# A change to a kernel

A Trainium2 kernel in raw Bass. Each change is traced through the code before it is run; then its result is given, and at the end why.

## The inputs

From the reference program:

~~~python
D_MODEL = 1024
BATCH = 1
SEQ = 256
DEPTH = 2
ATTN_HEADS = 8
HEAD_DIM = 64
ATTN_WIDTH = ATTN_HEADS * HEAD_DIM
LRU_BLOCKS = 8
LRU_BLOCK_W = 64
LRU_WIDTH = LRU_BLOCKS * LRU_BLOCK_W
MIX_WIDTH = ATTN_WIDTH + LRU_WIDTH
IN_COLS = 3 * ATTN_WIDTH + 2 * LRU_WIDTH
DILATED_PAIRS = ((128, 1), (512, 4), (2048, 16))
Q_BLOCK = 128
ROT_DIM = HEAD_DIM // 4
ROPE_THETA = 500000.0
ATTN_SCALE = 1.0 / math.sqrt(HEAD_DIM)
NEG_INF = -1e30
CONV_W = 4
LRU_C = 8.0
D_FF = 3584
N_EXPERTS = 8
TOP_K = 2
N_DENSE = (DEPTH + 1) // 2
N_MOE = DEPTH // 2
RMS_EPS = 1e-6
kernel_name = "hymba_dilated_rglru_moe_trunk"
_drawn_inputs = setup_inputs
def setup_inputs(seed: int = 0) -> dict:
    key = jax.random.key(seed)
    ks = jax.random.split(key, 26)
    f32 = jnp.float32
    def nrm(k, shape, fan_in):
        return jax.random.normal(k, shape, f32) * (fan_in ** -0.5)
    def gain(k, shape):
        return 1.0 + 0.02 * jax.random.normal(k, shape, f32)
    x = jax.random.normal(ks[0], (BATCH, SEQ, D_MODEL), f32)
    offset = jax.random.randint(ks[1], (BATCH, 1), 0, 4096, dtype=jnp.int32)
    positions = (offset + jnp.arange(SEQ, dtype=jnp.int32)[None, :]).astype(jnp.int32)
    u = jax.random.uniform(ks[2], (DEPTH, LRU_WIDTH), f32, 0.9, 0.999)
    a0 = u ** (1.0 / LRU_C)
    lru_lambda = jnp.log(a0) - jnp.log1p(-a0)
    return {
        "x": x,
        "positions": positions,
        "pre_mix_g": gain(ks[3], (DEPTH, D_MODEL)),
        "w_in": nrm(ks[4], (DEPTH, D_MODEL, IN_COLS), D_MODEL),
        "conv_w": nrm(ks[5], (DEPTH, CONV_W, LRU_WIDTH), CONV_W),
        "conv_b": 0.02 * jax.random.normal(ks[6], (DEPTH, LRU_WIDTH), f32),
        "w_rgate": nrm(ks[7], (DEPTH, LRU_BLOCKS, LRU_BLOCK_W, LRU_BLOCK_W), LRU_BLOCK_W),
        "b_rgate": 0.02 * jax.random.normal(ks[8], (DEPTH, LRU_WIDTH), f32),
        "w_igate": nrm(ks[9], (DEPTH, LRU_BLOCKS, LRU_BLOCK_W, LRU_BLOCK_W), LRU_BLOCK_W),
        "b_igate": 0.02 * jax.random.normal(ks[10], (DEPTH, LRU_WIDTH), f32),
        "lru_lambda": lru_lambda,
        "attn_out_g": gain(ks[11], (DEPTH, ATTN_WIDTH)),
        "lru_out_g": gain(ks[12], (DEPTH, LRU_WIDTH)),
        "w_out": nrm(ks[13], (DEPTH, MIX_WIDTH, D_MODEL), MIX_WIDTH),
        "post_mix_g": gain(ks[14], (DEPTH, D_MODEL)),
        "pre_ffn_g": gain(ks[15], (DEPTH, D_MODEL)),
        "post_ffn_g": gain(ks[16], (DEPTH, D_MODEL)),
        "dense_w_gate": nrm(ks[17], (N_DENSE, D_MODEL, D_FF), D_MODEL),
        "dense_w_up": nrm(ks[18], (N_DENSE, D_MODEL, D_FF), D_MODEL),
        "dense_w_down": nrm(ks[19], (N_DENSE, D_FF, D_MODEL), D_FF),
        "router_w": nrm(ks[20], (N_MOE, D_MODEL, N_EXPERTS), D_MODEL),
        "moe_w_gate": nrm(ks[21], (N_MOE, N_EXPERTS, D_MODEL, D_FF), D_MODEL),
        "moe_w_up": nrm(ks[22], (N_MOE, N_EXPERTS, D_MODEL, D_FF), D_MODEL),
        "moe_w_down": nrm(ks[23], (N_MOE, N_EXPERTS, D_FF, D_MODEL), D_FF),
    }
def setup_inputs(seed=0):
    import zlib
    import numpy as np
    out = dict(_drawn_inputs(seed))
    spreads = {}
    factors = {'b_rgate': 8.0, 'b_igate': 8.0}
    for name, (base, spread) in spreads.items():
        noise = np.random.default_rng([zlib.crc32(name.encode()), seed]).standard_normal(out[name].shape)
        drawn = base * np.exp(spread * noise) if base else spread * noise
        out[name] = __import__('jax').numpy.asarray(drawn.astype(out[name].dtype))
    for name, factor in factors.items():
        out[name] = (out[name] * factor).astype(out[name].dtype)
    return out
~~~

## The kernel

This version passes the check below. Parts that the changes do not touch are left out, as marked.

~~~python
from contextlib import ExitStack
import math
import numpy as np
import concourse.bass as bass
from concourse import mybir
F32 = mybir.dt.float32
F32R = mybir.dt.float32r
I32 = mybir.dt.int32
ALU = mybir.AluOpType
ACT = mybir.ActivationFunctionType
AX_X = mybir.AxisListType.X
P = 128
T = 256
TT = T // P
D = 1024
DK = D // P
LAYERS = 2
HEADS, DH = 8, 64
AW = HEADS * DH
LW = 512
LJ = LW // P
ROT = DH // 4
HALF = ROT // 2
TAPS = 4
FF = 3584
EXPERTS = 8
EPS = 1e-6
NEG = -1e30
SCALE = 1.0 / math.sqrt(DH)
UCOLS = 2048
HCOLS = UCOLS // 2
RING = 7
AHEAD = 7
FC = UCOLS // DK
NCH = FF // FC
FPC = FC // P
EC = 512
ENC = FF // EC
ETC = EC // P
C = 128
NCHUNK = -(-T // C)
NCAND = (NCHUNK - 1) * EXPERTS
NEXTRA = (2 * T - 1) // C
NITEM = EXPERTS + NEXTRA
assert NCHUNK == 2
IN_ORDER = [6, 7, 8, 9, 0, 1, 2, 3, 4, 5]
OUT_ORDER = [2, 3, 0, 1]
def dense_units():
    order = [("gate", 0), ("up", 0)]
    for c in range(1, NCH):
        order += [("gate", c), ("up", c), ("down", c - 1)]
    return order + [("down", NCH - 1)]
def expert_units():
    def two(kind, c):
        return [(kind, c, 0), (kind, c, 1)]
    order = two("gate", 0) + two("up", 0)
    for c in range(1, ENC):
        order += two("gate", c) + two("up", c) + two("down", c - 1)
    return order + two("down", ENC - 1)
DENSE_UNITS = dense_units()
EXPERT_UNITS = expert_units()
NEU = len(EXPERT_UNITS)
PRE = []
# ... lines 64 to 68 left out
NPRE = len(PRE)
assert NEU % RING == 0 and (2 * NEU) % AHEAD == 0
PRE_AT = {u: n for n, u in enumerate(PRE)}
PARAM_COLS = [("conv_w", LAYERS * LJ * TAPS),
# ... lines 73 to 75 left out
CONST_COLS = [("ident", P), ("tri", P), ("iota", P), ("mask", T), ("inv_freq", HALF),
              ("first", EXPERTS), ("chunk0", NCAND), ("cand_e", NCAND), ("nth", NEXTRA),
              ("row0", EXPERTS), ("row_gap", EXPERTS), ("last", EXPERTS)]
def columns(table):
    at, out = 0, {}
    for name, n in table:
        out[name] = (at, at + n)
        at += n
    return out, at
PAR, NPAR = columns(PARAM_COLS)
CON, NCON = columns(CONST_COLS)
# ... lines 87 to 89 left out
    def put(name, v):
        a, b = CON[name]
        c[:, a:b] = v
# ... lines 93 to 108 left out
PRE_MIX, ATTN, POST_MIX, PRE_FFN, POST_FFN = range(5)
def stat(layer, which, tt):
    return (layer * 5 + which) * TT + tt
def build(nc, x, positions, consts, params, gains, gate_blocks, in_units, out_units,
          dense_gate, dense_up, dense_down, moe_gate, moe_up, moe_down, out):
    with ExitStack() as ctx:
        def sb(name, shape, dt=F32):
            return ctx.enter_context(nc.sbuf_tensor(name, shape, dt))
        def sem(name):
            return ctx.enter_context(nc.semaphore(name))
# ... lines 119 to 159 left out
        cand = sb("cand", [P, 3, NCAND])
        is_cand = sb("is_cand", [P, NEXTRA, NCAND])
        cand_work = sb("cand_work", [P, NEXTRA, NCAND])
        row_gap = sb("row_gap", [P, EXPERTS])
        last_off = sb("last_off", [P, EXPERTS])
        row_at = sb("row_at", [P, EXPERTS])
        last_gate = sb("last_gate", [P, 3, TT])
        row_f = sb("row_f", [P, TT, EXPERTS])
        dest_f = sb("dest_f", [P, 2, TT])
        dest_i = sb("dest_i", [P, 2, TT], I32)
        pair_gate = sb("pair_gate", [P, 2, TT])
        u_pad = sb("u_pad", [P, LJ, T + TAPS - 1])
        extra_f = sb("extra_f", [P, 1 + NEXTRA])
        extra_i = sb("extra_i", [P, 1 + NEXTRA], I32)
        def flat(t):
            return t[:, :, :].rearrange("p a b -> p (a b)")
        v_at = hn[:, :, 0:AW]
        o_at = hn[:, :, AW:2 * AW]
        rot = flat(lru_g)[:, 0:4 * 2 * HEADS * HALF].rearrange("p (a h d) -> p a h d", a=4, d=HALF)
        masked = flat(lru_d)[:, 0:6 * P].rearrange("p (a c) -> p a c", a=2)
        probs = flat(lru_g)[:, 0:6 * P].rearrange("p (a c) -> p a c", a=2)
        probsT = flat(lru_a)[:, 0:6 * P].rearrange("p (a c) -> p a c", a=2)
        junk = flat(lru_b)
        logitsT = flat(lru_g)[:, 0:T]
        silu = flat(lru_a).rearrange("p (a c) -> p a c", a=2)
        prod = flat(lru_b).rearrange("p (a c) -> p a c", a=2)
        ye = flat(lru_d)
        pick = flat(lru_g)[:, 0:TT * C].rearrange("p (t c) -> p t c", t=TT)
        pick_g = flat(lru_g)[:, TT * C:2 * TT * C].rearrange("p (t c) -> p t c", t=TT)
        pick_gT = flat(lru_g)[:, 2 * TT * C:2 * TT * C + T]
        rows_in = hn[:, 0, :]
        y_pair = [qk, hn]
        q_hi, k_hi = act_hi, act_lo
        q_lo, k_lo = hT_lo[:, 0:LJ, :], hT_hi[:, 0:LJ, :]
        psum = ctx.enter_context(nc.psum_tensor("psum", [P, 8, 512], F32))
        ps = [psum[:, i, :] for i in range(8)]
        NORM_BANKS = (0, 1, 6, 7)
        def cc(name, a=None, b=None):
            lo, hi = CON[name]
            return con[:, lo + (a or 0):(lo + b) if b is not None else hi]
        def pc(name, i):
            lo, _ = PAR[name]
            return par[:, lo + i:lo + i + 1]
        ident = cc("ident")
        x_loaded = [sem(f"x_loaded{i}") for i in range(TT)]
        consts_loaded = sem("consts_loaded")
        params_loaded = sem("params_loaded")
        pos_loaded = sem("pos_loaded")
        pre_gain_loaded = sem("pre_gain_loaded")
        gain_loaded = sem("gain_loaded")
        blocks_loaded = [sem(f"blocks_loaded{i}") for i in range(2)]
        unit_loaded = [sem(f"unit_loaded{i}") for i in range(RING)]
        hi_ready = sem("hi_ready")
        lo_ready = sem("lo_ready")
        half_done = sem("half_done")
        cleared = sem("cleared")
        sumsq_ready = sem("sumsq_ready")
        half_sq = sem("half_sq")
        pool_chain = sem("pool_chain")
        rstd_ready = sem("rstd_ready")
        hn_ready = sem("hn_ready")
        norm_tr = sem("norm_tr")
        hT_hi_ready = sem("hT_hi_ready")
        hT_ready = sem("hT_ready")
        angles_ready = sem("angles_ready")
        cs_ready = sem("cs_ready")
        explam_ready = sem("explam_ready")
        sp_ready = sem("sp_ready")
        rw_hi_ready = sem("rw_hi_ready")
        u_evac = sem("u_evac")
        conv_ready = sem("conv_ready")
        gelu_ready = sem("gelu_ready")
        gates_mm = sem("gates_mm")
# ... lines 233 to 296 left out
        x_rows = nc.dram_tensor("x_rows", ((NITEM + 1) * C, D), F32, kind="Internal").ap()
        y_rows = nc.dram_tensor("y_rows", (NITEM * C, D), F32, kind="Internal").ap()
# ... lines 299 to 302 left out
        def _(sync):
# ... lines 304 to 308 left out
            source = {"gate": dense_gate, "up": dense_up, "down": dense_down}
            for n, (kind, layer, i) in enumerate(PRE):
                if n >= RING:
                    sync.wait_ge(lo_ready, 2 * (n - RING + 1))
# ... lines 313 to 320 left out
            def item_loads(item, expert, final=False):
                for n, (kind, c, i) in enumerate(EXPERT_UNITS):
                    sync.wait_ge(lo_ready, item * (2 * NEU) + 2 * (NPRE + n - RING + 1))
                    sync.dma_start(ring[:, (NPRE + n) % RING, :],
                                   source_e[kind][expert, 2 * c + i]).then_inc(unit_loaded[(NPRE + n) % RING], 16)
                    if (kind, c, i) == ("gate", 4, 0) and not final:
                        sync.wait_ge(scattered, 16 * 2 * TT)
                        sync.wait_ge(gathered, item * 2 + 2)
                        sync.dma_start(rows_in, x_items[item + 1]).then_inc(rows_loaded, 16)
# ... lines 330 to 338 left out
            for tt in range(TT):
                for half, ready in enumerate((x_half, x_updated)):
                    d = slice(half * 512, (half + 1) * 512)
                    sync.wait_ge(ready, TT * (2 * LAYERS - 1) + tt + 1)
# ... lines 343 to 345 left out
        def _(pool):
            pool.memset(mhalf[:, :], -0.5).then_inc(pool_chain, 1)
            n = 1
            for layer in range(LAYERS):
                for which in (PRE_MIX, ATTN, POST_MIX, PRE_FFN, POST_FFN):
                    width = AW if which == ATTN else D
                    for tt in range(TT):
                        r = stat(layer, which, tt)
                        offset = EPS
                        if which == PRE_FFN or (layer, which) == (1, PRE_MIX):
                            pool.wait_ge(half_sq, TT * (2 * layer + (which == PRE_FFN) - 1) + tt + 1)
                            pool.tensor_scalar(ms_a[:, r:r + 1], ssq_a[:, r:r + 1], 1.0 / width, EPS,
                                               ALU.mult, ALU.add).then_inc(pool_chain, 1)
# ... lines 359 to 366 left out
                        pool.tensor_tensor(rstd[:, r:r + 1], ms[:, r:r + 1], mhalf[:, :],
                                           ALU.pow).then_inc(rstd_ready, 1)
                    if (layer, which) == (0, PRE_FFN):
                        pool.memset(flat(lru_g), 0.0).then_inc(rows_zero, 1)
                    if (layer, which) == (1, PRE_FFN):
                        pool.wait_ge(y_stored, 32)
                        pool.wait_ge(dest_ready, 1)
# ... lines 374 to 385 left out
        @block.tensor
        def _(pe):
            def product(dst, stationary, moving, start, stop):
                s_hi, s_lo = stationary
                m_hi, m_lo = moving
                pe.matmul(dst, s_hi, m_hi, start=start, stop=False)
                pe.matmul(dst, s_hi, m_lo, start=False, stop=False)
                return pe.matmul(dst, s_lo, m_hi, start=False, stop=stop)
            def warm(n, bank):
                for _ in range(n):
                    pe.matmul(ps[bank], ones[:, :], ones[:, :].unsqueeze(1).to_broadcast([P, 4, P]),
                              start=True, stop=True)
            def half_at(h):
                return w_hi[:, h % AHEAD, :], w_lo[:, h % AHEAD, :]
            def cols(w, lo, n, width):
                return lambda k: tuple(v[:, k * width + lo:k * width + lo + n] for v in w)
            def hT(k, a=0, b=T):
                return hT_hi[:, k, a:b], hT_lo[:, k, a:b]
            def norm_transposes(layer, which):
                n = 2 * layer + (which == PRE_FFN)
                if n == 0:
                    pe.wait_ge(cleared, 1)
                warm(5, 0)
                if n == 0:
                    pe.wait_ge(consts_loaded, 16)
                for tt in range(TT):
                    if n > 0 and tt == 1:
                        warm(1, 2)
                    for s in range(2):
                        pe.wait_ge(hn_ready, 2 * (TT * n + tt) + s + 1)
                        for k in range(4):
                            mm = pe.transpose(ps[NORM_BANKS[2 * tt + s]][:, k * P:(k + 1) * P],
                                              hn[:, tt, (4 * s + k) * P:(4 * s + k + 1) * P], ident)
                        mm.then_inc(norm_tr, 1)
                warm(1 + (n == 0), 2)
            def norm_wait(layer, which, s):
                pe.wait_ge(hT_ready, 4 * (2 * layer + (which == PRE_FFN)) + 3 + s)
            def channels(n, bank, layer=None):
                for s in range(2):
                    if layer is not None:
                        norm_wait(layer, PRE_MIX, s)
                    pe.wait_ge(lo_ready, 2 * n + s + 1)
                    for j in range(2):
                        w = cols(half_at(2 * n + s), j * P, P, FC)
                        for k in range(4):
                            mm = product(ps[bank + j][:, 0:T], w(k), hT(4 * s + k),
                                         start=(s == 0 and k == 0), stop=(s == 1 and k == 3))
                    mm.then_inc(half_done, 1)
            def tokens(n, bank, i, halves=(0, 1)):
                for s in halves:
                    pe.wait_ge(lo_ready, 2 * n + s + 1)
                    w = cols(half_at(2 * n + s), 0, EC, EC)
                    for tt in range(TT):
                        for k in range(2):
                            kk = 4 * i + 2 * s + k
                            mm = product(ps[bank + tt], hT(kk, tt * P, (tt + 1) * P), w(k),
                                         start=(kk == 0), stop=(kk == DK - 1))
                    mm.then_inc(half_done, 1)
            def last_rows(n, stationary):
                pe.wait_ge(lo_ready, 2 * n + 2)
                for tt in range(TT):
                    for s in range(2):
                        for half in range(2):
                            w = cols(half_at(2 * n + s), half * 512, 512, D)(0)
                            mm = product(ps[2 + 2 * tt + half], stationary(s, tt), w, start=False, stop=(s == 1))
                        if tt == TT - 1:
                            mm.then_inc(half_done, 1)
                    if tt == 0:
                        mm.then_inc(tile0_done, 1)
            def mixer(layer):
                first = PRE_AT[("in", layer, 0)]
                norm_transposes(layer, PRE_MIX)
                channels(first, 0, layer)
# ... lines 459 to 493 left out
                def scores(h):
                    if h >= 2:
                        pe.wait_ge(masked_ready, HEADS * layer + h - 1)
                    lo = (h % 2) * DH
                    def q(a, b):
                        return q_hi[lo:lo + DH, h // 2, a:b], q_lo[lo:lo + DH, h // 2, a:b]
                    def k(a, b):
                        return k_hi[lo:lo + DH, h // 2, a:b], k_lo[lo:lo + DH, h // 2, a:b]
                    product(ps[h % 2][:, 0:P], q(0, P), k(0, P), start=True, stop=True)
                    product(ps[h % 2][:, P:3 * P], q(P, T), k(0, T), start=True, stop=True).then_inc(scores_ready, 1)
                def turn(h):
                    pe.wait_ge(probs_ready, HEADS * layer + h + 1)
                    if h >= 2:
                        pe.wait_ge(probsT_ready, HEADS * layer + h - 1)
                    for b in range(3):
                        mm = pe.transpose(ps[4 + h % 2][:, b * P:(b + 1) * P], probs[:, h % 2, b * P:(b + 1) * P], ident)
                    mm.then_inc(probs_tr, 1)
                def weigh(h):
                    pe.wait_ge(probsT_ready, HEADS * layer + h + 1)
                    if h == 0:
                        pe.wait_ge(v_evac, layer + 1)
                    d = slice(h * DH, (h + 1) * DH)
                    pT = probsT[:, h % 2, :]
                    pe.matmul(ps[6][:, d], pT[:, 0:P], v_at[:, 0, d], start=True, stop=True)
                    pe.matmul(ps[7][:, d], pT[:, P:2 * P], v_at[:, 0, d], start=True, stop=False)
                    pe.matmul(ps[7][:, d], pT[:, 2 * P:3 * P], v_at[:, 1, d],
                              start=False, stop=True).then_inc(pv_done, 1)
# ... lines 521 to 527 left out
                def project(n, s, k):
                    pe.wait_ge(lo_ready, 2 * n + s + 1)
                    for tt in range(TT):
                        for half in range(2):
                            w = cols(half_at(2 * n + s), half * 512, 512, D)(0)
                            mm = product(ps[2 + 2 * tt + half], hT(k, tt * P, (tt + 1) * P), w,
                                         start=(k == LJ), stop=False)
                    mm.then_inc(half_done, 1)
# ... lines 536 to 551 left out
            def dense():
                norm_transposes(0, PRE_FFN)
                for n, (kind, c) in enumerate(DENSE_UNITS):
                    n += PRE_AT[("gate", 0, 0)]
                    bank = (0, 6)[c % 2]
                    if kind == "gate" and c >= 2:
                        pe.wait_ge(prod_ready, c - 1)
                    if kind == "down":
# ... lines 560 to 565 left out
                    for s in range(2):
                        if (kind, c) == ("gate", 0):
                            norm_wait(0, PRE_FFN, s)
                        pe.wait_ge(lo_ready, 2 * n + s + 1)
                        if kind == "down":
                            f = FPC * (c % 2) + s
                            for tt in range(TT):
                                a = (act_hi[:, f, tt * P:(tt + 1) * P], act_lo[:, f, tt * P:(tt + 1) * P])
                                for half in range(2):
                                    w = cols(half_at(2 * n + s), half * 512, 512, D)(0)
                                    mm = product(ps[2 + 2 * tt + half], a, w, start=(c == 0 and s == 0),
                                                 stop=False)
                        else:
                            at = T * (kind == "up")
                            for f in range(FPC):
                                w = cols(half_at(2 * n + s), f * P, P, FC)
                                for k in range(4):
                                    mm = product(ps[bank + f][:, at:at + T], w(k), hT(4 * s + k),
                                                 start=(s == 0 and k == 0), stop=(s == 1 and k == 3))
                        mm.then_inc(half_done, 1)
            mixer(0)
            dense()
            mixer(1)
            norm_transposes(1, PRE_FFN)
            for k in range(DK):
                if k % 4 == 0:
                    norm_wait(1, PRE_FFN, k // 4)
                mm = product(ps[4][0:EXPERTS, 0:T], (rw_hi[:, k, :], rw_lo[:, k, :]), hT(k),
                             start=(k == 0), stop=(k == DK - 1))
# ... lines 595 to 608 left out
            def gather(b, bank):
                for k in range(4):
                    for tt in range(TT):
                        mm = pe.matmul(ps[bank][:, k * C:(k + 1) * C],
                                       hn[:, tt, (4 * b + k) * P:(4 * b + k + 1) * P], pick[:, tt, :],
                                       start=(tt == 0), stop=(tt == TT - 1))
                mm.then_inc(gathered, 1)
            def turn_rows(b, bank):
                for k in range(4):
                    mm = pe.transpose(ps[bank][:, k * C:(k + 1) * C], rows_in[:, (4 * b + k) * P:(4 * b + k + 1) * P],
                                      ident)
                return mm
# ... lines 621 to 627 left out
            def expert_item(item, final):
                def turn_prod(c):
                    pe.wait_ge(prod_ready, item * ENC + (NCH + c + 1))
                    for f in range(ETC):
                        mm = pe.transpose(ps[6][:, f * C:(f + 1) * C], prod[:, c % 2, f * P:(f + 1) * P], ident)
                    mm.then_inc(prod_tr, 1)
                for n, (kind, c, i) in enumerate(EXPERT_UNITS):
                    if (kind, c) == ("gate", 0):
                        pe.wait_ge(tok_ready, item * 2 + (i + 1))
                    if (kind, c, i) == ("up", c, 0) and c >= 1:
                        turn_prod(c - 1)
                    if final and (kind, c, i) == ("down", 0, 1):
                        pe.wait_ge(pick_g_ready, 1)
                        for tt in range(TT):
                            mm = pe.transpose(ps[7][:, tt * P:(tt + 1) * P], pick_g[:, tt, :], ident)
                        mm.then_inc(pick_tr, 1)
                    if (kind, c, i) == ("down", ENC - 2, 1):
# ... lines 645 to 648 left out
                        turn_prod(ENC - 1)
                    if kind == "down" and i == 0:
                        pe.wait_ge(act_ready, item * ENC + (NCH + c + 1))
                    for s in range(2):
                        h = 2 * (NPRE + n) + s
                        pe.wait_ge(lo_ready, item * (2 * NEU) + (h + 1))
                        if kind == "down":
                            f = 2 * i + s
                            a = (act_hi[:, f, (c % 2) * P:(c % 2 + 1) * P], act_lo[:, f, (c % 2) * P:(c % 2 + 1) * P])
                            for half in range(2):
                                w = cols(half_at(h), half * 512, 512, D)(0)
                                mm = product(ps[4 + half], a, w, start=(c == 0 and f == 0),
                                             stop=(c == ENC - 1 and f == ETC - 1))
                        else:
                            w = cols(half_at(h), 0, EC, EC)
# ... lines 664 to 672 left out
            pe.wait_ge(ye_ready, extras + (EXPERTS + 1))
            for o, bank in enumerate((2, 3, 6, 7)):
                tt, half = o // 2, o % 2
                pe.matmul(ps[bank], pick_gT[:, tt * P:(tt + 1) * P],
                          ye[:, half * 512:(half + 1) * 512], start=True, stop=True).then_inc(comb_ready, 1)
        @block.scalar
        def _(act):
            act.dma_start(pos_i[:, :], positions).then_inc(pos_loaded, 16)
            def load_layer(layer):
                if layer == 0:
                    act.wait_ge(cleared, 2)
                else:
                    act.wait_ge(gates_mm, LJ * layer)
                for h in range(2):
                    act.dma_start(blocks[h * 64:(h + 1) * 64, :, :, h * 64:(h + 1) * 64],
                                  gate_blocks[layer, h]).then_inc(blocks_loaded[h], 16)
                act.dma_start(gain[:, 1:3, :], gains[LAYERS * 2 + 2 * layer:LAYERS * 2 + 2 * layer + 2]
                              .partition_broadcast(P)).then_inc(gain_loaded, 16)
            def load_pre_gain(n):
                act.wait_ge(hn_ready, 2 * TT * n)
                act.dma_start(gain[:, 0, :], gains[n:n + 1].partition_broadcast(P)).then_inc(pre_gain_loaded, 16)
            split_next = [0]
            def split_hi(h, item=None):
                n = h // 2
                loaded, done = 16 * (n // RING + 1), h - AHEAD + 1
                if item is not None:
                    loaded, done = item * (16 * NEU // RING) + loaded, item * (2 * NEU) + done
                if h % 2 == 0:
                    act.wait_ge(unit_loaded[n % RING], loaded)
                if h >= AHEAD:
                    act.wait_ge(half_done, done)
                act.activation(w_hi[:, h % AHEAD, :], ring[:, n % RING, (h % 2) * HCOLS:(h % 2 + 1) * HCOLS],
                               ACT.Copy).then_inc(hi_ready, 1)
            def keep_up(units, halves=AHEAD):
                while split_next[0] < 2 * units + halves:
                    split_hi(split_next[0])
                    split_next[0] += 1
            def sumsq(r, rows):
                if r >= 1:
                    act.wait_ge(sumsq_ready, r)
                act.activation(junk[:, 0:rows.free_size()], rows, ACT.Square,
                               accum_out=ssq[:, r:r + 1]).then_inc(sumsq_ready, 1)
            def sumsq_x(layer, which):
                for tt in range(TT):
                    s = 2 * layer + (which == PRE_FFN)
# ... lines 718 to 729 left out
            def tokens_of(tt):
                return psum[:, 2 + 2 * tt:4 + 2 * tt, :].rearrange("p a b -> p (a b)")
            def norm_hi(layer, which):
                n = 2 * layer + (which == PRE_FFN)
                for b, bank in enumerate(NORM_BANKS):
                    if n == 0 and b == 2:
                        keep_up(0, 1)
                    tt, s = b // 2, b % 2
                    act.wait_ge(norm_tr, 4 * n + b + 1)
                    act.activation(hT_hi[:, 4 * s:4 * s + 4, tt * P:(tt + 1) * P],
                                   ps[bank].rearrange("p (a t) -> p a t", a=4), ACT.Copy).then_inc(hT_hi_ready, 1)
            def small_functions():
                act.wait_ge(params_loaded, 16)
                a, b = PAR["router_w"]
                act.activation(rw_hi[:, :, :], par[:, a:b].rearrange("p (k e) -> p k e", k=DK),
                               ACT.Copy).then_inc(rw_hi_ready, 1)
                act.wait_ge(angles_ready, 1)
                act.activation(cs[:, :, :, :], small[:, 2:4, :, :], ACT.Sin).then_inc(cs_ready, 1)
                act.wait_ge(explam_ready, 1)
                act.activation(sp[:, 1, :], sp[:, 0, :], ACT.Exp, scale=-1.0).then_inc(explam_ready, 1)
            sumsq_x(0, PRE_MIX)
            def mixer(layer):
# ... lines 752 to 794 left out
                act.activation(lru_b[:, 0, :], ps[0][:, 0:T], ACT.Sqrt, bias=eps[:, :],
                               scale=1.0 / LW).then_inc(rmsR_ready, 1)
                for i, (bank, hi) in enumerate(((4, q_hi), (6, k_hi))):
                    act.wait_ge(qk_tr, 4 * layer + 2 * (i + 1))
                    act.activation(hi[:, :, :],
                                   psum[:, bank:bank + 2, :].rearrange("p b (a t) -> p (b a) t", a=2),
                                   ACT.Copy).then_inc(qkT_hi_ready, 1)
                for h in range(HEADS):
# ... lines 803 to 805 left out
                    act.wait_ge(masked_ready, HEADS * layer + h + 1)
                    for tt, c in enumerate((slice(0, P), slice(P, 3 * P))):
                        ins = act.activation(probs[:, h % 2, c], masked[:, h % 2, c], ACT.Exp, scale=SCALE,
                                             bias=negmax[:, h % 2, 2 + tt:3 + tt], accum_out=den[:, h, tt:tt + 1])
# ... lines 810 to 829 left out
                sumsq(stat(layer, POST_MIX, 1), tokens_of(1))
                sumsq_x(layer, PRE_FFN)
                norm_hi(layer, PRE_FFN)
                if layer + 1 < LAYERS:
                    load_pre_gain(2 * layer + 2)
                keep_up(first + 14)
            mixer(0)
            n0 = PRE_AT[("gate", 0, 0)]
            for n, (kind, c) in enumerate(DENSE_UNITS):
                if (kind, c) == ("gate", 2):
                    act.wait_ge(rows_zero, 1)
# ... lines 841 to 864 left out
            def tok_hi(first):
                for b, bank in enumerate((7, 3)):
                    act.wait_ge(gathered, first + (b + 1))
                    act.activation(hT_hi[:, 4 * b:4 * b + 4, 0:C], ps[bank].rearrange("p (k c) -> p k c", k=4),
                                   ACT.Copy).then_inc(tok_hi_ready, 1)
# ... lines 870 to 872 left out
            def expert_item(item, final):
                def turned_hi(c):
                    act.wait_ge(prod_tr, item * ENC + (c + 1))
                    act.activation(act_hi[:, :, (c % 2) * P:(c % 2 + 1) * P], ps[6].rearrange("p (f c) -> p f c", f=ETC),
                                   ACT.Copy).then_inc(act_hi_ready, 1)
                for n, (kind, c, i) in enumerate(EXPERT_UNITS):
                    if kind == "up" and i == 1:
                        act.wait_ge(half_done, item * (2 * NEU) + 2 * (NPRE + n + 1))
                        act.activation(silu[:, c % 2, :], ps[2 * (c % 2)], ACT.Silu).then_inc(silu_ready, 1)
                    if kind == "gate" and i == 1 and c >= 1:
                        turned_hi(c - 1)
                    if (kind, c, i) == ("down", ENC - 2, 0):
                        turned_hi(ENC - 1)
                    if final and (kind, c, i) == ("gate", 1, 0):
                        act.wait_ge(y_stored, item * 16 + 32)
                        act.activation(ssq[:, 0:1], eps[:, :], ACT.Copy).then_inc(y_all, 1)
                    if final and (kind, c, i) == ("down", 0, 1):
                        act.wait_ge(pick_tr, 1)
                        act.activation(pick_gT, ps[7][:, 0:T], ACT.Copy).then_inc(pick_gT_ready, 1)
                    if not final and (kind, c, i) == ("down", ENC - 1, 0):
                        tok_hi(item * 2 + 2)
                    if (kind, c, i) == ("down", ENC - 1, 1):
# ... lines 895 to 914 left out
        def _(dve):
            links = [0]
            def link(ins):
                links[0] += 1
                ins.then_inc(dve_chain, 1)
                dve.wait_ge(dve_chain, links[0])
            split_next = [0]
            def split_lo(h, item=None):
                ready = h + 1 if item is None else item * (2 * NEU) + (h + 1)
                dve.wait_ge(hi_ready, ready)
                dve.tensor_tensor(w_lo[:, h % AHEAD, :],
                                  ring[:, (h // 2) % RING, (h % 2) * HCOLS:(h % 2 + 1) * HCOLS],
                                  w_hi[:, h % AHEAD, :].bitcast(F32), ALU.subtract).then_inc(lo_ready, 1)
            def keep_up(units, halves=AHEAD):
                while split_next[0] < 2 * units + halves:
                    split_lo(split_next[0])
                    split_next[0] += 1
            def minus(dst, value, hi):
                return dve.tensor_tensor(dst, value, hi.bitcast(F32), ALU.subtract)
# ... lines 934 to 960 left out
            def router_lo():
                dve.wait_ge(rw_hi_ready, 1)
                a, b = PAR["router_w"]
                minus(rw_lo[:, :, :], par[:, a:b].rearrange("p (k e) -> p k e", k=DK), rw_hi[:, :, :])
            la, lb = PAR["lru_lambda"]
            lam = par[:, la:lb]
            def softplus_start():
                dve.wait_ge(params_loaded, 16)
                dve.scalar_tensor_tensor(out=sp[:, 0, :], in0=lam, scalar=-1.0, in1=lam, op0=ALU.mult,
                                         op1=ALU.max).then_inc(explam_ready, 1)
            def softplus():
                dve.wait_ge(explam_ready, 2)
                link(dve.tensor_scalar(sp[:, 0, :], sp[:, 1, :], 2.0, None, ALU.add))
                link(dve.reciprocal(sp[:, 0, :], sp[:, 0, :]))
                link(dve.tensor_tensor(sp[:, 0, :], sp[:, 0, :], sp[:, 1, :], ALU.mult))
                link(dve.tensor_tensor(sp[:, 1, :], sp[:, 0, :], sp[:, 0, :], ALU.mult))
                link(dve.tensor_scalar(sp[:, 2, :], sp[:, 1, :], 1.0 / 17, None, ALU.mult))
                for m in (15, 13, 11, 9, 7, 5, 3):
                    link(dve.scalar_tensor_tensor(out=sp[:, 2, :], in0=sp[:, 2, :], scalar=1.0 / m, in1=sp[:, 1, :],
                                                  op0=ALU.add, op1=ALU.mult))
                link(dve.scalar_tensor_tensor(out=sp[:, 2, :], in0=sp[:, 2, :], scalar=1.0, in1=sp[:, 0, :],
                                              op0=ALU.add, op1=ALU.mult))
                link(dve.tensor_scalar(sp[:, 1, :], lam, -1.0, 0.0, ALU.mult, ALU.max))
                link(dve.tensor_scalar(sp[:, 1, :], sp[:, 1, :], 4.0, None, ALU.mult))
                link(dve.scalar_tensor_tensor(out=sp[:, 3, :], in0=sp[:, 2, :], scalar=8.0, in1=sp[:, 1, :],
                                              op0=ALU.mult, op1=ALU.add))
                dve.tensor_scalar(sp[:, 2, :], sp[:, 3, :], -2.0, None, ALU.mult).then_inc(sp_ready, 1)
            def normalise(layer, which):
                n = 2 * layer + (which == PRE_FFN)
                dve.wait_ge(pre_gain_loaded, 16 * (n + 1))
                for tt in range(TT):
                    r = stat(layer, which, tt)
                    dve.wait_ge(rstd_ready, r + 1)
                    for d in (slice(0, D // 2), slice(D // 2, D)):
                        dve.scalar_tensor_tensor(out=hn[:, tt, d], in0=xs[:, tt, d], scalar=rstd[:, r:r + 1],
                                                 in1=gain[:, 0, d], op0=ALU.mult, op1=ALU.mult).then_inc(hn_ready, 1)
                for b, bank in enumerate(NORM_BANKS):
                    if n == 0 and b == 2:
                        keep_up(0, 1)
                    tt, s = b // 2, b % 2
                    dve.wait_ge(hT_hi_ready, 4 * n + b + 1)
                    at = (slice(None), slice(4 * s, 4 * s + 4), slice(tt * P, (tt + 1) * P))
                    minus(hT_lo[at], ps[bank].rearrange("p (a t) -> p a t", a=4), hT_hi[at]).then_inc(hT_ready, 1)
            def post_norm(layer, which, src):
                dve.wait_ge(gain_loaded, 16 * (layer + 1))
                g = 1 + (which == POST_FFN)
                for tt in range(TT):
                    r = stat(layer, which, tt)
                    if src is from_banks:
                        dve.wait_ge(sumsq_ready, r + 1)
                    link(dve.tensor_tensor(hn[:, tt, :], src(tt), gain[:, g, :], ALU.mult))
                    dve.wait_ge(rstd_ready, r + 1)
                    for d, done in ((slice(0, 512), x_half), (slice(512, D), x_updated)):
                        dve.scalar_tensor_tensor(out=xs[:, tt, d], in0=hn[:, tt, d], scalar=rstd[:, r:r + 1],
                                                 in1=xs[:, tt, d], op0=ALU.mult, op1=ALU.add).then_inc(done, 1)
            def from_banks(tt):
                return psum[:, 2 + 2 * tt:4 + 2 * tt, :].rearrange("p a b -> p (a b)")
            def rotate(layer, tt):
                heads = qk[:, tt, :].rearrange("p (h d) -> p h d", d=DH)
                t1, t2 = heads[:, :, 0:HALF], heads[:, :, HALF:ROT]
                sin = cs[:, 0, tt, :].unsqueeze(1).to_broadcast([P, 2 * HEADS, HALF])
                cos = cs[:, 1, tt, :].unsqueeze(1).to_broadcast([P, 2 * HEADS, HALF])
                if tt > 0:
                    dve.wait_ge(rot_ready, TT * layer + tt)
                dve.tensor_tensor(rot[:, 0, :, :], t1, cos, ALU.mult)
                dve.tensor_tensor(rot[:, 1, :, :], t2, sin, ALU.mult)
                dve.tensor_tensor(rot[:, 2, :, :], t2, cos, ALU.mult)
                link(dve.tensor_tensor(rot[:, 3, :, :], t1, sin, ALU.mult))
                dve.tensor_tensor(t1, rot[:, 0, :, :], rot[:, 1, :, :], ALU.subtract)
                dve.tensor_tensor(t2, rot[:, 2, :, :], rot[:, 3, :, :], ALU.add).then_inc(rot_ready, 1)
            def mixer(layer):
                first = PRE_AT[("in", layer, 0)]
                normalise(layer, PRE_MIX)
                if layer == 0:
                    keep_up(first, 2)
                    softplus_start()
# ... lines 1037 to 1083 left out
                keep_up(first + 9)
                for i, (bank, hi, lo) in enumerate(((4, q_hi, q_lo), (6, k_hi, k_lo))):
                    dve.wait_ge(qkT_hi_ready, 2 * layer + i + 1)
                    minus(lo[:, :, :], psum[:, bank:bank + 2, :].rearrange("p b (a t) -> p (b a) t", a=2),
                          hi[:, :, :]).then_inc(qkT_ready, 1)
                def mask_head(h):
                    dve.wait_ge(scores_ready, HEADS * layer + h + 1)
                    if h >= 2:
                        dve.wait_ge(probs_ready, HEADS * layer + h - 1)
                    dve.tensor_tensor_reduce(masked[:, h % 2, 0:P], ps[h % 2][:, 0:P], cc("mask", P, T), 1.0, 3 * NEG,
                                             ALU.add, ALU.max, negmax[:, h % 2, 0:1])
                    link(dve.tensor_tensor_reduce(masked[:, h % 2, P:3 * P], ps[h % 2][:, P:3 * P], cc("mask"), 1.0,
                                                  3 * NEG, ALU.add, ALU.max, negmax[:, h % 2, 1:2]))
                    dve.tensor_scalar(negmax[:, h % 2, 2:4], negmax[:, h % 2, 0:2], -SCALE, None,
                                      ALU.mult).then_inc(masked_ready, 1)
                def turned(h):
                    dve.wait_ge(probs_tr, HEADS * layer + h + 1)
                    if h >= 2:
                        dve.wait_ge(pv_done, HEADS * layer + h - 1)
                    dve.tensor_copy(probsT[:, h % 2, :], ps[4 + h % 2][:, 0:3 * P]).then_inc(probsT_ready, 1)
# ... lines 1104 to 1147 left out
                dve.wait_ge(x_updated, TT * (2 * layer + 1))
                normalise(layer, PRE_FFN)
                keep_up(first + 14)
            mixer(0)
            n0 = PRE_AT[("gate", 0, 0)]
            for n, (kind, c) in enumerate(DENSE_UNITS):
                if kind == "up":
                    bank = (0, 6)[c % 2]
# ... lines 1156 to 1171 left out
            def col(i):
                return top[:, i, :].unsqueeze(2).to_broadcast([P, TT, EXPERTS])
            first = cc("first").unsqueeze(1).to_broadcast([P, TT, EXPERTS])
            def one_hot(logits, best, dst):
                link(dve.tensor_reduce(top[:, best, :], logits, AX_X, ALU.max))
                link(dve.tensor_tensor(lg[:, 4, :, :], logits, col(best), ALU.is_equal))
                link(dve.tensor_tensor(lg[:, 4, :, :], lg[:, 4, :, :], first, ALU.mult))
                link(dve.tensor_reduce(top[:, 4, :], lg[:, 4, :, :], AX_X, ALU.max))
                link(dve.tensor_tensor(dst, lg[:, 4, :, :], col(4), ALU.is_equal))
# ... lines 1181 to 1195 left out
            def tok_lo(first):
                for b, bank in enumerate((7, 3)):
                    dve.wait_ge(tok_hi_ready, first + (b + 1))
                    minus(hT_lo[:, 4 * b:4 * b + 4, 0:C], ps[bank].rearrange("p (k c) -> p k c", k=4),
                          hT_hi[:, 4 * b:4 * b + 4, 0:C]).then_inc(tok_ready, 1)
            def by_chunk(v):
                return v.rearrange("p (m e) -> p m e", e=EXPERTS)
# ... lines 1203 to 1238 left out
            def expert_item(item, final):
                def turned_lo(c):
                    dve.wait_ge(act_hi_ready, item * ENC + (NCH + c + 1))
                    minus(act_lo[:, :, (c % 2) * P:(c % 2 + 1) * P], ps[6].rearrange("p (f c) -> p f c", f=ETC),
                          act_hi[:, :, (c % 2) * P:(c % 2 + 1) * P]).then_inc(act_ready, 1)
                for n, (kind, c, i) in enumerate(EXPERT_UNITS):
                    if kind == "up" and i == 1:
                        dve.wait_ge(silu_ready, item * ENC + (NCH + c + 1))
                        dve.tensor_tensor(prod[:, c % 2, :], silu[:, c % 2, :], ps[2 * (c % 2) + 1],
                                          ALU.mult).then_inc(prod_ready, 1)
                    if kind == "gate" and i == 1 and c >= 1:
                        turned_lo(c - 1)
                    if (kind, c, i) == ("down", ENC - 2, 0):
                        turned_lo(ENC - 1)
                    if final and (kind, c, i) == ("gate", 1, 0):
                        last_picks()
                    if final and kind in ("gate", "up") and (c, i) == (ENC - 1, 0):
                        paired(kind == "up")
                    if not final and (kind, c, i) == ("down", ENC - 1, 0):
                        tok_lo(item * 2 + 2)
                    if final and (kind, c, i) == ("down", ENC - 1, 1):
                        dve.wait_ge(half_done, item * (2 * NEU) + 2 * (NPRE + NEU))
                        dve.tensor_copy(ye[:, 512:1024], ps[5]).then_inc(ye_ready, 1)
# ... lines 1262 to 1265 left out
            def last_picks():
                dve.tensor_tensor(last_gate[:, 0, :], lg[:, 1, :, EXPERTS - 1], pair_gate[:, 0, :], ALU.mult)
                link(dve.tensor_tensor(last_gate[:, 1, :], lg[:, 3, :, EXPERTS - 1], pair_gate[:, 1, :], ALU.mult))
                link(dve.tensor_tensor(last_gate[:, 2, :], last_gate[:, 0, :], last_gate[:, 1, :], ALU.add))
                for tt in range(TT):
                    ins = dve.tensor_scalar(pick_g[:, tt, :], cc("iota", 0, C), slot[:, tt, EXPERTS - 1:EXPERTS],
                                            last_gate[:, 2, tt:tt + 1], ALU.is_equal, ALU.mult)
                ins.then_inc(pick_g_ready, 1)
            def paired(tt):
                dve.wait_ge(y_gathered[tt], 16 * 2)
                link(dve.tensor_scalar(qk[:, tt, :], qk[:, tt, :], pair_gate[:, 0, tt:tt + 1], None, ALU.mult))
                dve.scalar_tensor_tensor(out=qk[:, tt, :], in0=hn[:, tt, :], scalar=pair_gate[:, 1, tt:tt + 1],
                                         in1=qk[:, tt, :], op0=ALU.mult, op1=ALU.add).then_inc(y_ready, 1)
# ... lines 1279 to 1289 left out
def kernel(**inputs):
# ... lines 1291 to 1294 left out
    def per_partition(v, pieces):
        return v.reshape(LAYERS, pieces, P).transpose(2, 0, 1).reshape(P, LAYERS * pieces)
# ... lines 1297 to 1300 left out
    def columns_in_units(w):
        n, _, cols = w.shape
        return keep(w.reshape(n, DK, P, cols // FC, FC).transpose(0, 3, 2, 1, 4).reshape(n, cols // FC, P, UCOLS))
    def rows_in_units(w):
        n, rows, _ = w.shape
        return keep(w.reshape(n, rows // 256, 2, P, D).transpose(0, 1, 3, 2, 4).reshape(n, rows // 256, P, UCOLS))
    def columns_in_half_units(w):
        n, _, cols = w.shape
        w = w.reshape(n, 2, 4, P, cols // EC, EC).transpose(0, 4, 1, 3, 2, 5)
        return keep(w.reshape(n, 2 * cols // EC, P, UCOLS))
    def gate_block(w):
        return w.reshape(LAYERS, LJ, 2, 64, 64).transpose(0, 2, 3, 1, 4)
# ... lines 1313 to 1331 left out
    args = {n: nc.dram_tensor(n, v.shape, mybir.dt.from_np(v.dtype), kind="ExternalInput").ap()
            for n, v in arrays.items()}
    args["out"] = nc.dram_tensor("out", (TT, P, D), F32, kind="ExternalOutput").ap()
# ... lines 1335 to 1338 left out
~~~

## The check

Each version is built for the chip and then run in the instruction-level simulator with its race detector on. The run must end, and the outputs must be finite and agree with the reference within bounds. A version can fail by a data race, a semaphore race, a deadlock, NaN or inf, wrong values, a read of memory that it has not written, or a refusal by the build. The simulator fills memory that was never written with NaN and refuses most reads of bytes that still belong to an earlier tile.

## Change 1, to the kernel above

~~~diff
--- before.py
+++ after.py
@@ -419,7 +419,7 @@
                         mm.then_inc(norm_tr, 1)
                 warm(1 + (n == 0), 2)
             def norm_wait(layer, which, s):
-                pe.wait_ge(hT_ready, 4 * (2 * layer + (which == PRE_FFN)) + 3 + s)
+                pe.wait_ge(hT_ready, 4 * (2 * layer + (which == PRE_FFN)) + 2 * (s + 1))
             def channels(n, bank, layer=None):
                 for s in range(2):
                     if layer is not None:
@@ -994,10 +994,10 @@
                     for d in (slice(0, D // 2), slice(D // 2, D)):
                         dve.scalar_tensor_tensor(out=hn[:, tt, d], in0=xs[:, tt, d], scalar=rstd[:, r:r + 1],
                                                  in1=gain[:, 0, d], op0=ALU.mult, op1=ALU.mult).then_inc(hn_ready, 1)
-                for b, bank in enumerate(NORM_BANKS):
-                    if n == 0 and b == 2:
+                for b in (0, 2, 1, 3):
+                    tt, s, bank = b // 2, b % 2, NORM_BANKS[b]
+                    if n == 0 and b == 1:
                         keep_up(0, 1)
-                    tt, s = b // 2, b % 2
                     dve.wait_ge(hT_hi_ready, 4 * n + b + 1)
                     at = (slice(None), slice(4 * s, 4 * s + 4), slice(tt * P, (tt + 1) * P))
                     minus(hT_lo[at], ps[bank].rearrange("p (a t) -> p a t", a=4), hT_hi[at]).then_inc(hT_ready, 1)
~~~

### Trace

1. Hunks, in order.
 - Hunk 1, tensor queue: `norm_wait` now waits on `hT_ready` for 4n + 2(s+1), where n = `2 * layer + (which == PRE_FFN)`. Before, the count was 4n + 3 + s.
 - Hunk 2, vector queue, `normalise`: the four `minus` instructions run in the order b = 0, 2, 1, 3. `bank` is now `NORM_BANKS[b]`, and `keep_up(0, 1)` moves to just before b = 1 when n == 0. It touches PSUM banks 0, 6, 1, 7, `hT_lo`, `hT_hi`, `hT_hi_ready`, `hT_ready` and `w_lo`.

2. Index map from `tt, s, bank = b // 2, b % 2, NORM_BANKS[b]` with `NORM_BANKS = (0, 1, 6, 7)`:
 - b=0: tt 0, s 0, bank 0.
 - b=2: tt 1, s 0, bank 6.
 - b=1: tt 0, s 1, bank 1.
 - b=3: tt 1, s 1, bank 7.
 `tt`, `s` and `bank` are computed before use. Each `at` slice still matches the transposes, which write `ps[NORM_BANKS[2 * tt + s]]` from `hn` blocks 4s+k.

3. Do the new counts give the matmuls their data? At n = 0, s = 0 the wait is 2, reached after b=0 and b=2. These fill k 0..3 of `hT_lo` for both token tiles. At s = 1 the wait is 4, so everything is there. At n = 3 the counts are 14 and 16, on a base of 12 from three earlier calls. `hT_ready` rises only from this in-order queue in the printed lines, so the number means the first two of the new order. The data side holds.

4. Is `hT_hi` present? The scalar queue increments `hT_hi_ready` in the order 0, 1, 2, 3. The vector waits become 1, 3, 2, 4 plus 4n. The wait for 3 implies hi copies 0, 1 and 2, so the later wait for 2 is already met. PE observing `hT_ready` at 2 therefore has hi for both s = 0 blocks. Closed by `dve.wait_ge(hT_hi_ready, 4 * n + b + 1)`.

5. Can the moved `keep_up(0, 1)` block? `split_lo(0)` waits for `hi_ready` 1. The scalar queue runs its own `keep_up(0, 1)` before its b == 2, and `split_hi(0)` waits only on `unit_loaded[0]`, because h < AHEAD skips `half_done`. The vector b=2 wait for count 3 follows that split on the scalar queue, and nothing there waits on the vector split. No cycle.

6. What else did the old count of 3 protect? It also meant that the `minus` of b=0, 1, 2 had finished reading banks 0, 1 and 6. The first consumer is `channels(first, 0, layer)`. At s = 0 it passes `norm_wait`, then `pe.wait_ge(lo_ready, 2 * n + s + 1)`, and writes `ps[bank + j][:, 0:T]` for j = 0, 1, so banks 0 and 1.
 - Bank 0: its reader b=0 is covered by count 2.
 - Bank 1: its reader is now the third `minus`, raising `hT_ready` to 3. PE starts at 2.

7. Does `lo_ready` close that gap? If `first` is 0 the count needed is 1. `split_lo(0)` supplies it from the moved `keep_up(0, 1)`, which is issued before the b=1 `minus`. The increment attaches to the split and says nothing about the later read. A larger `first` would need lines of the mixer that are left out, so layer 0 mixing is not the sole evidence: `dense` is checked next.

8. `dense`, unit ("gate", 0): `bank = (0, 6)[c % 2]` is 0, and f runs over FPC = 2, writing `ps[bank + f][:, at:at + T]`, banks 0 and 1. At s = 0 the waits are `norm_wait(0, PRE_FFN, 0)`, now 4+2 = 6, and a `lo_ready` count whose splits belong to weight units, ahead of normalisation or after it. If the split was kept ahead, nothing covers the b=1 read. The same hole appears.

9. Could the twelve products into bank 0 order the accesses? Four k times three matmuls run before j = 1, which gives only elapsed time. The Trainium skill says engines are independent and synchronise only through semaphores, and that PE writing against VectorE reading one bank and quadrant is a `PSUM_COLLISION`. The j = 1 matmul with `start=True` overwrites columns 0..255 of bank 1, which the `minus` reads as part of 512. No wait between them names `hT_ready` 3; that is not needed until s = 1.

10. Remaining places: bank 7 is covered at s = 1 by count 4. The router product writes bank 4, outside the norm banks. Warm matmuls use bank 2.

11. Ranking: data, counts and liveness hold. The one fault is the unordered pair on bank 1, PE write against the vector `minus` of b=1, met first in the layer 0 mixer. The forecast is a data race reported by the detector; possible wrong values would come only behind it.

Verdict before the run: it fails with a data race (chance of passing: 5 in 100).

### Result

The version failed with a data race.

~~~text
PsumBankConflict: PSUM bank conflict (core 0): PE WRITE(psum) and the earlier DVE READ(psum) both use PSUM bank 1, partitions 0-31, and nothing orders them: the earlier instruction is DVE instruction #12 and engine PE is only synchronized with DVE instructions through #11.
Prior Instruction I-7583 : DVE TensorTensor wait:S[hT_hi_ready]>=2 out=[dt.float32r@hT_lo_set+1024:[[2048, 128], [256, 4], [1, 128]]] in=[dt.float32@psum_set+512:[[4096, 128], [1, 512]], dt.float32@hT_hi_set+1024:[[2048, 128], [256, 4], [1, 128]]] op=AluOpType.subtract  update:S[hT_ready]++1
Current Instruction I-1068 :  PE Matmult out=[dt.float32@psum_set+512:[[4096, 128], [1, 256]]] in=[dt.float32r@hT_hi_set:[[2048, 128], [1, 256]], dt.float32r@w_hi_set+128:[[7168, 128], [1, 128]]] start_tensor_calc=True stop_tensor_calc=False tile_size=(128, 128) tile_position=(0, 0) 
~~~

## Trying a fix

Step 6 found this: DVE instruction #12, waiting for `hT_hi_ready`>=2, is the b=1 `minus` reading bank 1, while PE, synchronized through #11, writes it. Exchanging banks 1 and 6 puts both s = 0 blocks in the banks that count 2 frees, preserving the early start.

~~~diff
--- before.py
+++ after.py
@@ -194,5 +194,5 @@
         psum = ctx.enter_context(nc.psum_tensor("psum", [P, 8, 512], F32))
         ps = [psum[:, i, :] for i in range(8)]
-        NORM_BANKS = (0, 1, 6, 7)
+        NORM_BANKS = (0, 6, 1, 7)
         def cc(name, a=None, b=None):
             lo, hi = CON[name]
~~~

Transposes, scalar copies and subtractions all index `NORM_BANKS`, so they move together. Banks 0 and 1 are read by the first two subtractions; banks 6 and 7 are finished at count 4, before later products can reach them. The same holds for `dense`. The new risk is that bank 6 is overwritten one transpose group earlier, against readers in left-out lines; the `hn_ready` dependency likely covers them. A hidden `hT_ready` consumer remains a smaller risk. Chance of passing: 88 in 100.

The patched version passed the check.

The run confirms that exchanging the banks removes the reported conflict and brings no new fault that the check finds; the patched version was not run on a chip. It cures the fault with no added wait and keeps the b = 0, 2, 1, 3 order and the early count. The same line also serves the dense gate unit of step 8. The forecast's cover for earlier readers of bank 6 rested on left-out lines.

## Why change 1 failed

The rule comes from the Trainium skill's PSUM page: two engines must be semaphore-guarded by bank and quadrant, not by the data alone. Before the change, count 3 covered the subtractions b = 0, 1 and 2, and so both banks that the s = 0 products write. On a chip an overlap raises `PSUM_COLLISION` and can spoil the read, and the matmul may overwrite values that `hT_lo` still needs.

The trace in hindsight. The verdict before the run was right. Step 6 decided it: count 2 leaves bank 1's reader pending, and step 7 saw that `lo_ready` does not close the gap.

Step 10 is false in "Warm matmuls use bank 2": `warm(5, 0)` writes bank 0, and the later warm calls of `norm_transposes` use bank 2.

Step 7 left `first` open because the lines filling `PRE` are not printed. The message settles that the write to bank 1 was reached with PE synchronized only through DVE #11. The second place, the dense gate in step 8, rested partly on unseen split timing, and no run shows it failing. The patched version covers it too, since count 6 there stands for the reads of banks 0 and 1.

To carry over. When a change reorders PSUM readers or lowers the count a matmul waits for, list which banks and quadrants that count proves read. Compare them with every bank and quadrant written before a later wait covers the remaining readers, not only with the data the matmul needs.
